# A change to a kernel

A Trainium2 kernel in raw Bass. Each change is traced through the code before it is run; then its result is given, and at the end why.

## The inputs

From the reference program:

~~~python
D_MODEL = 1024
BATCH = 1
SEQ = 512
DEPTH = 2
N_A_LAYERS = DEPTH // 2
N_B_LAYERS = DEPTH - N_A_LAYERS
EPS = 1e-6
CHUNK = 128
A_WIDTH = 2 * D_MODEL
A_GROUP_WIDTH = 256
A_GROUPS = A_WIDTH // A_GROUP_WIDTH
HEAD_DIM = 128
DILATED_GROUPS = ((128, 1), (512, 4), (2048, 16))
N_GROUPS = len(DILATED_GROUPS)
Q_HEADS_PER_GROUP = D_MODEL // HEAD_DIM
KV_HEADS_PER_GROUP = 2
Q_PER_KV = Q_HEADS_PER_GROUP // KV_HEADS_PER_GROUP
N_Q_HEADS = N_GROUPS * Q_HEADS_PER_GROUP
N_KV_HEADS = N_GROUPS * KV_HEADS_PER_GROUP
B_WIDTH = Q_HEADS_PER_GROUP * HEAD_DIM
BAND = 128
DEPTH_2 = 1
HEAD_DIM_2 = 64
FOX_HEADS = 8
DIFF_HEADS = 4
FOX_WIDTH = FOX_HEADS * HEAD_DIM_2
DIFF_WIDTH = DIFF_HEADS * 2 * HEAD_DIM_2
MIX_WIDTH = FOX_WIDTH + DIFF_WIDTH
IN_WIDTH = 3 * FOX_WIDTH + FOX_HEADS + 3 * DIFF_WIDTH
D_FF = ((8 * D_MODEL // 3 + 255) // 256) * 256
BLOCK_Q = 128
_drawn_inputs = setup_inputs
def setup_inputs(seed=0):
    out = dict(first_inputs(seed))
    for name, value in second_inputs(seed + 1).items():
        if name != "x":
            out[name + "_2"] = value
    return out
def setup_inputs(seed=0):
    import zlib
    import numpy as np
    out = dict(_drawn_inputs(seed))
    spreads = {}
    factors = {'a_ada_b': 8.0,
     'a_norm_g': 4.894,
     'a_sgu_g': 8.0,
     'a_b_spatial': 8.0,
     'kv_ada_b': 8.0,
     'kv_norm_g': 8.0,
     'k_norm_g': 8.0,
     'b_ada_b': 8.0,
     'b_norm_g': 8.0,
     'b_q_norm_g': 8.0,
     'ln1_g_2': 42.424,
     'ln2_g_2': 42.761,
     'b_f_2': 192.487,
     'fox_qk_g_2': 59.235,
     'diff_qk_g_2': 64.0,
     'diff_lam_2': 3.196,
     'diff_norm_g_2': 200.0}
    for name, (base, spread) in spreads.items():
        noise = np.random.default_rng([zlib.crc32(name.encode()), seed]).standard_normal(out[name].shape)
        drawn = base * np.exp(spread * noise) if base else spread * noise
        out[name] = __import__('jax').numpy.asarray(drawn.astype(out[name].dtype))
    for name, factor in factors.items():
        out[name] = (out[name] * factor).astype(out[name].dtype)
    return out
~~~

## The kernel

This version passes the check below. Parts that the changes do not touch are left out, as marked.

~~~python
import math
import numpy as np
import concourse.bass as bass
from concourse import mybir
from concourse.alu_op_type import AluOpType as ALU
F32 = mybir.dt.float32
F32R = mybir.dt.float32r
ACT = mybir.ActivationFunctionType
AX = mybir.AxisListType.X
P = 128
TOK = 512
TB = TOK // P
# ... lines 13 to 113 left out
def program(nc, d):
# ... lines 115 to 167 left out
    ones_r = at("ones_r", [P, P], take(4 * P), F32R)
    half_r = at("half_r", [P, P], take(4 * P), F32R)
    eps_tile = at("eps_tile", [P, 1], take(4, 32))
    ident, ones = consts[:, K_ID:K_ID + P], ones_r[:, :].bitcast(F32)
# ... lines 172 to 270 left out
    G = [nc.alloc_psum_tensor(f"acc{n}", [P, TOK], F32) for n in range(4)]
# ... lines 272 to 274 left out
    AD = nc.alloc_psum_tensor("ada", [P, TOK], F32)
    FIRST_KV = (G[2], G[3], T0, T1)
    X_BANK, Y_BANK, Z_BANK = (T0, T1), (NB, AD), (G[0], G[2])
    FIRST_V = ((G[0], T0, G[1], T1), (G[2], AD, G[3], NB))
# ... lines 279 to 293 left out
    mm_done, acc_freed, v_gelu_done = sem("mm_done"), sem("acc_freed"), sem("v_gelu_done")
# ... lines 295 to 367 left out
        before = sum(2 if kind == 2 else 1 for kind, qb in UNITS2[:u])
        return before, before % 2
    block = nc.Block()
    with block:
# ... lines 372 to 492 left out
        def _(pool):
# ... lines 494 to 507 left out
            nc.gpsimd.memset(ones_r[:, :].bitcast(F32), 1.0).then_inc(ones_ready, 1)
# ... lines 509 to 537 left out
        def _(act):
# ... lines 539 to 798 left out
            def fox_round(a):
                act.wait_ge(pv2_done, 12 * a + 12)
                nc.scalar.activation(m_hi[:, a, :], AD[:, :], ACT.Copy).then_inc(mhi_done, 1)
# ... lines 802 to 992 left out
        def _(dve):
# ... lines 994 to 1093 left out
            def shift_sum(i, n):
                dve.wait_ge(bias_done, i + 1)
                sums = AD[:, 0:2 * n].rearrange("p (h e) -> p h e", e=2)
                nc.vector.tensor_reduce(w_shift[:, 0:n], sums, AX, ALU.add).then_inc(bias_ready, 1)
            def rescale(n, acc, mm, dilate=False):
                dve.wait_ge(mm_done, mm)
# ... lines 1100 to 1103 left out
            def update_x(m, acc, gate, mm, n, dilate=False):
                dve.wait_ge(mm_done, mm)
# ... lines 1106 to 1266 left out
            def head_output(n, p):
                dve.wait_ge(pv_done, 4 * (n - 1))
                nc.vector.tensor_tensor(yb[:, :], z_b[p][:, :], AD[:, :], ALU.mult).then_inc(head_out, 1)
# ... lines 1270 to 1465 left out
            def fox_rest(a):
                dve.wait_ge(mhi_done, 2 * a + 1)
                nc.vector.tensor_tensor(m_lo[:, a, :], AD[:, :], f32(m_hi[:, a, :]), ALU.subtract).then_inc(mlo_done, 1)
# ... lines 1469 to 1757 left out
        def _(pe):
            def mm(out, lhsT, rhs, start, stop):
                return nc.tensor.matmul(out, lhsT, rhs, start=start, stop=stop)
            def split(out, parts, n, pieces):
                for kt in pieces:
                    a_hi, a_lo, b_hi, b_lo = parts(kt)
                    mm(out, a_hi, b_hi, kt == 0, False)
                    mm(out, a_hi, b_lo, False, False)
                    last = mm(out, a_lo, b_hi, False, kt == n - 1)
                return last
            def columns(out, par, half, kts, hi, lo_kt, pieces=None):
                n = 256 if kts <= KT else P
                wh = w_hi[par][:, 0:kts * n].rearrange("p (k n) -> p k n", k=kts)
                wl = w_lo[par][:, 0:kts * n].rearrange("p (k n) -> p k n", k=kts)
                for kt in pieces or range(kts):
                    a_hi, a_lo = wh[:, kt, P * half:P * half + P], wl[:, kt, P * half:P * half + P]
                    mm(out, a_hi, hi[:, kt, :], kt == 0, False)
                    mm(out, a_hi, lo_kt(kt), False, False)
                    last = mm(out, a_lo, hi[:, kt, :], False, kt == kts - 1)
                return last
            def h_lo_of(kt):
                return h_lo[:, kt, :]
            def rows(out, par, t, lo, n, pieces=range(KT), h=(h_hi, h_lo), w=(wv_hi, wv_lo)):
                wh = w[0][par][:, :].rearrange("p (k n) -> p k n", k=KT)
                wl = w[1][par][:, :].rearrange("p (k n) -> p k n", k=KT)
                s = slice(P * t, P * t + P)
                return split(out, lambda kt: (h[0][:, kt, s], h[1][:, kt, s], wh[:, kt, lo:lo + n], wl[:, kt, lo:lo + n]), KT, pieces)
            def chunk_ready(u, par):
                pe.wait_ge(lo_done, 2 * u + par - 1)
            def h_ready(e, kt):
                pe.wait_ge(hlo_done, 8 * e + kt + 1)
            def add_squares(k, norm, sq=sq):
                pe.wait_ge(sq_added, 6 * k + 6)
                pe.wait_ge(newton_done, norm)
                mm(NB[:, :], ones, sq_sum[:, :], True, False)
                pe.wait_ge(sq_ready, 8 * k + 8)
                mm(NB[:, :], ones, sq[1][:, :], False, True).then_inc(sum_done, 1)
            def xg_lo_of(m):
                return xg_lo[m][:, :]
            def shift_bias(i, par, halves, kts):
                pe.wait_ge(shift_ready, 2 * i + 2)
                wh = w_hi[par][:, :].rearrange("p (k n) -> p k n", k=KT)
                wl = w_lo[par][:, :].rearrange("p (k n) -> p k n", k=KT)
                for kt in kts:
                    for half in range(halves):
                        s, out = slice(P * half, P * half + P), AD[:, 2 * half:2 * half + 2]
                        mm(out, wh[:, kt, s], sh_pair[:, kt, :], (kt, half) == (0, 0), False)
                        last = mm(out, wl[:, kt, s], sh_pair[:, kt, :], False, (kt, half) == (KT - 1, halves - 1))
                if kts[-1] == KT - 1:
                    last.then_inc(bias_done, 1)
            def raw_chunk(i, w, halves, hi, lo_kt, freed, k, norm, sq=sq):
                chunk_ready(*divmod(w, 2))
                for half in range(halves):
                    pe.wait_ge(acc_freed, freed + half)
                for kt in range(KT):
                    pe.wait_ge(xglo_done, 8 * i + kt + 1)
                    for half in range(halves):
                        last = columns(G[half][:, :], w % 2, half, KT, hi, lo_kt, (kt,))
                        if kt == KT - 1:
                            last.then_inc(mm_done, 1)
                    if kt == 1:
                        add_squares(k, norm, sq)
                    if kt < 6:
                        shift_bias(i, w % 2, halves, ((0,), (1,), (2,), (3,), (4, 5), (6, 7))[kt])
            def stay_busy(n):
                for _ in range(n):
                    mm(AD[:, :], idle[:, 0:P], idle[:, :], True, True)
            pe.wait_ge(one_ready, 1)
            pe.wait_ge(c_loaded, 16)
            for n in range(2):
                mm(G[n][:, :], one_row[:, :], c_in[:, TOK * n:TOK * n + TOK], True, True).then_inc(c_spread_in, 1)
            pe.wait_ge(idle_ready, 1)
            stay_busy(6)
            pe.wait_ge(ones_ready, 1)
            for i in range(KT // 2):
                pe.wait_ge(sq_added, (1, 2, 4, 6)[i])
                last = mm(NB[:, :], ones, sq_first[2 * i][:, :], i == 0, i == KT // 2 - 1)
            last.then_inc(sum_done, 1)
            stay_busy(16)
            def v_pair(u, first=False):
                for par in range(2):
                    chunk_ready(u, par)
                    for hb in range(2):
                        ge(pe, v_gelu_done, 4 * u + 2 * par + hb - 3)
# ... lines 1842 to 1847 stand in the diff
            pe.wait_ge(csil_ready, 2)
            for kt in range(KT):
                pe.wait_ge(hx_done, kt + 1)
                if kt % 4 == 0:
                    pe.wait_ge(w_first_loaded[kt // 4], 32)
                for par in range(2):
                    for t in range(TB):
                        last = mm(FIRST_V[par][t][:, 0:256], h_full[:, kt, P * t:P * t + P], w_first[par][:, kt, :], kt == 0, kt == KT - 1)
                        if kt == KT - 1 and t % 2 == 1:
                            last.then_inc(mm_done, 1)
            def rows_late(out, par, t, n):
                wh = wv_hi[par][:, :].rearrange("p (k n) -> p k n", k=KT)
                wl = wv_lo[par][:, :].rearrange("p (k n) -> p k n", k=KT)
                s = slice(P * t, P * t + P)
                for kt in range(KT):
                    mm(out, h_hi[:, kt, s], wh[:, kt, 0:n], kt == 0, False)
                    mm(out, h_hi[:, kt, s], wl[:, kt, 0:n], False, False)
                for kt in range(KT):
                    h_ready(0, kt)
                    last = mm(out, h_lo[:, kt, s], wh[:, kt, 0:n], False, kt == KT - 1)
                return last
            v_pair(1, True)
            with pe.Fori(2, W_UZ // 2) as u:
                v_pair(u)
            def uz_pair(u):
                jj = 2 * u - W_UZ
                for par in range(2):
                    j = jj + par
                    chunk_ready(u, par)
                    if isinstance(u, int):
                        pe.wait_ge(v_gelu_done, 2 * (W_UZ - 2 + par) + 2)
                    else:
                        pe.wait_ge(acc_freed, 2 * j - 2)
                    for half in range(2):
                        columns(G[2 * par + half][:, :], par, half, KT, h_hi, h_lo_of).then_inc(mm_done, 1)
                    pe.wait_ge(v_staged, j + 1)
                    ge(pe, mix_freed, j - 1)
                    for c in range(TB):
                        mixed_c = mm((T0, T1)[par][:, P * c:P * c + P], v_stage[par][:, c, :], ws_t[:, u - W_UZ // 2, :], True, True)
                    mixed_c.then_inc(mix_done, 1)
            pe.wait_ge(ws_ready, 1)
            uz_pair(W_UZ // 2)
            with pe.Fori(W_UZ // 2 + 1, W_OUTA // 2) as u:
                uz_pair(u)
            def out_a(u, first=False):
                for par in range(2):
                    m = 2 * u - W_OUTA + par
                    chunk_ready(u, par)
                    pe.wait_ge(acc_freed, 4 * u + 2 * par - 18)
                    for piece in (range(KT), range(KT, AT - 2), range(AT - 2, AT)):
                        if first and par == 0:
                            pe.wait_ge(ylo_done, piece[-1] + 1)
                        last = columns(G[2 * par][:, :], par, 0, AT, y_hi, lambda kt: y_lo[:, :, P * kt:P * kt + P], piece)
                    last.then_inc(mm_done, 2)
            out_a(W_OUTA // 2, True)
            with pe.Fori(W_OUTA // 2 + 1, W_KV // 2) as u:
                out_a(u)
            def hk_lo_of(kt):
                return hk_lo[:, kt, :]
            def sum_squares(k, n, lhs, hi, lo):
                pe.wait_ge(qlo_ready, n)
                pe.wait_ge(newton_done, k)
                mm(NB[:, :], lhs[:, :], hi[:, :], True, False)
                mm(NB[:, :], lhs[:, :], lo[:, :], False, True).then_inc(sum_done, 1)
            def k_squares(c, half):
                sum_squares(N_K + 2 * c + half, 2 * c + half + 1, ones_r, sq_hi_k[half], sq_lo_k[half])
            for c in range(NKV // 2):
                w = W_KV + 2 * c
                if c == 0:
                    raw_chunk(0, w, 2, h_hi, h_lo_of, 2 * w - 19, 1, N_X1, sq_a)
                else:
                    if c == 1:
                        pe.wait_ge(key_lo_half, 1)
                    else:
                        chunk_ready(w // 2, 0)
                    for half in range(2):
                        pe.wait_ge(acc_freed, 2 * w + half - 19)
                        split_at = 2 if c == 1 else 4
                        columns(G[half][:, :], 0, half, KT, hk_hi, hk_lo_of, range(split_at))
                        if (c, half) == (1, 0):
# ... lines 1928 to 1955 left out
            def head(n, p, attend, project, prior):
# ... lines 1957 to 1990 left out
                def squares(mi):
                    sum_squares(k + mi, k + mi - N_Q + NKV + 1, ones_r, sq_hi_q, sq_lo_q)
                def scores(c):
# ... lines 1994 to 1999 left out
                    for b in (c - 1, c):
                        if b >= 0:
                            lo = P * (b - c + 1)
                            mm(bank[:, lo:lo + P], q_n[q][0][:, s], natural(k_t[:, q, :], b), True, True)
                    mm(bank[:, 256:384], q_n[q][1][:, s], k_t[:, 2 + q, s], True, True)
                    mm(bank[:, 384:512], q_n[q][2][:, s], k_t[:, 4 + q, s], True, True).then_inc(qk_done, 1)
                def spread_stats():
                    pe.wait_ge(apart_done, m + 1)
                    mm(T1[:, 0:64], spread, row_apart[:, :, :].rearrange("p c n -> p (c n)"), True, True).then_inc(spread_done, 1)
# ... lines 2009 to 2052 left out
            def values(m, q, c):
# ... lines 2054 to 2056 left out
                for n, (tile, lo) in enumerate(TURNS[c]):
                    weights = p_t[c % 2][:, P * n:P * n + P]
                    if c < 2:
                        last = mm(natural(AD[:, :], tile), v_b[:, tile - 1 + lo // P, P * q:P * q + P], weights, (c, n) == (0, 0), False)
                    else:
                        g = lo // P - 1
                        last = mm(AD[:, P * tile:P * tile + P], v_b[:, tile, P * (2 * g + q):P * (2 * g + q + 1)], weights, False, (c, n) == (3, 3))
# ... lines 2064 to 2120 left out
            def scores2(n):
# ... lines 2122 to 2126 left out
                for e in range(2):
# ... lines 2128 to 2130 left out
                    score = mm(G[2 + e][:, 0:(qb + 1) * P], qk[a % 2][kind][half, P * qb:P * qb + P], qk[a % 2][kind + 1][half, 0:(qb + 1) * P],
# ... lines 2132 to 2140 left out
            def values2(n):
# ... lines 2142 to 2153 left out
                for b in range(qb + 1):
                    s = slice(P * b, P * b + P)
                    if kind == 2:
                        last = mm(T1[:, q], v_2[a % 2][:, b, P:2 * P], pt_2[n % 3][:, s], b == 0, b == qb)
                    else:
                        for e in range(2):
                            half = slice(64 * e, 64 * e + 64)
                            last = mm(AD[half, q], v_2[a % 2][:, b, half], pt_2[(n - 1 + e) % 3][:, s], b == 0, b == qb)
# ... lines 2162 to 2184 left out
            for t in range(1, 5):
# ... lines 2186 to 2188 left out
                for u in range(12):
# ... lines 2190 to 2227 left out
                    if a >= 1 and u == (0 if project else 1):
                        head_squares(norm_d(a - 1), ones_r)
# ... lines 2230 to 2232 left out
            def last_values():
                head_squares(norm_d(3), ones_r)
# ... lines 2235 to 2396 left out
    ada = [mod_weights[name][:, P * j:P * j + P].T for name, j in MOD_COLUMNS]
# ... lines 2398 to 2404 left out
    arrays.update(weights=weights, ada=np.stack(ada[FIRST_MODS:]), ada_first=ada_first, vecs=np.concatenate(rows, axis=0).T, tiles=tiles, blocks=blocks,
                  x=src["x"][0].T.reshape(KT, P, TOK).transpose(1, 0, 2),
                  spatial=src["a_w_spatial"][0].transpose(2, 0, 1), forget=w_in_2[:, :, 1536:1544])
# ... lines 2408 to 2418 left out
~~~

## The check

Each version is built for the chip and then run in the instruction-level simulator with its race detector on. The run must end, and the outputs must be finite and agree with the reference within bounds. A version can fail by a data race, a semaphore race, a deadlock, NaN or inf, wrong values, a read of memory that it has not written, or a refusal by the build. The simulator fills memory that was never written with NaN and refuses most reads of bytes that still belong to an earlier tile.

## Change 1, to the kernel above

~~~diff
--- before.py
+++ after.py
@@ -1842,6 +1842,7 @@
                         for t in range(2):
                             if first and (par, hb, t) == (0, 0, 0):
                                 last = rows_late(G[0][:, 0:256], 0, 0, 256)
+                                mm(AD[:, 0:96], ones_r[:, :], ones_r[:, 0:96], True, True)
                             else:
                                 last = rows(G[2 * par + hb][:, 256 * t:256 * t + 256], par, 2 * hb + t, 0, 256)
                         last.then_inc(mm_done, 1)
~~~

### Trace

1. The diff has one hunk, in `v_pair`, on the branch `first and (par, hb, t) == (0, 0, 0)`. After `rows_late(G[0][:, 0:256], 0, 0, 256)` it adds `mm(AD[:, 0:96], ones_r[:, :], ones_r[:, 0:96], True, True)`. It touches PSUM bank `AD`, columns 0 to 95 on all 128 partitions, and reads `ones_r`. It carries no semaphore, and `last` still names the matmul of `rows_late`.

2. How often does it run? `v_pair(1, True)` is the only printed call with `first` true, and the branch is taken for one (par, hb, t). The matmul is therefore issued once, before the `Fori` over `u`.

3. Are the operands legal? `ones_r` is an F32R tile of [128, 128] in SBUF. The stationary operand has 128 columns and the moving operand has 96, giving an output of [128, 96] F32, or 384 bytes, inside one 2 KiB bank. `sum_squares` already takes `ones_r` as `lhs[:, :]`. This closes as legal.

4. Is `ones_r` written before this read? Pool runs `nc.gpsimd.memset(ones_r[:, :].bitcast(F32), 1.0).then_inc(ones_ready, 1)`. PE runs `pe.wait_ge(ones_ready, 1)` before the first sums, much earlier on the same queue. The bytes are ordered, and this closes.

5. Does the added line disturb a count? The line `last.then_inc(mm_done, 1)` follows the loop over t. At t = 1, `last` is rebound to the result of `rows(G[0][:, 256:512], ...)`. The increment stays on that later matmul, so `mm_done` keeps its values.

6. What does `AD` hold at this point? `FIRST_V = ((G[0], T0, G[1], T1), (G[2], AD, G[3], NB))`. Just before `v_pair(1, True)`, the first V matmuls write `FIRST_V[par][t][:, 0:256]`. For par 1, t 1 that is `AD[:, 0:256]`. So `AD` columns 0 to 255 hold live V results, and the new write covers 96 of them.

7. In which order are those results announced? At kt = 7, `mm_done` rises after each odd t: first for G0 and T0, second for G1 and T1, third for G2 and AD, fourth for G3 and NB. The consumer reports through `v_gelu_done`, four increments for this first pair. Its body is left out, but the waits of the next pair show the intended mapping.

8. Which waits stand before the added matmul? With u = 1, the line `ge(pe, v_gelu_done, 4 * u + 2 * par + hb - 3)` gives 1 for (0, 0), 2 for (0, 1), 3 for (1, 0) and 4 for (1, 1). The added matmul sits under (0, 0), so only `v_gelu_done >= 1` holds. That releases G0 with T0. The reuse of G2, which shares its announcement with AD, waits for 3, and that wait comes later on the PE queue.

9. Does another wait imply that AD was read? `chunk_ready(1, 0)` is `lo_done >= 1`, which concerns weight parts. Inside `rows_late`, `h_ready(0, kt)` waits for `hlo_done` up to 8, which concerns the low part of h. That input is independent of the gelu of V, and the name and structure of `rows_late` show it arriving during the first matmuls. The producers' queues are left out. No printed line makes either semaphore follow the third gelu.

10. Could timing alone hide it? `rows_late` issues 24 matmuls of 256 columns first, so the gelu may often have finished. Elapsed time is still not an order. The Trainium skill states that engines run in parallel and synchronize only through semaphores, and that a TensorE write meeting a ScalarE or VectorE read on one bank and quadrant is a `PSUM_COLLISION`. The read of `AD[:, 0:256]` and this write share the bank and every quadrant, as well as bytes.

11. Does the write harm later uses of `AD`? The next printed writer is `shift_bias`, on the same PE queue, whose first matmul has `start` true for (kt, half) = (0, 0). That clears the bits of the bank again (not its data), so no later matmul there adds onto what the added matmul wrote.

12. Weighing: the operands, the counts and later accumulation close. The write into `AD` under a wait of 1, where release needs 3, stays open. If it landed before the gelu, V would also be wrong (sums of ones, 128), but the unordered pair comes first under a race detector. The residual doubt is an unseen order through `hlo_done`. The forecast is a data race on the `AD` bank between the PE write and the gelu read.

Verdict before the run: it fails with a data race (chance of passing: 9 in 100).

### Result

The version failed with a data race.

~~~text
PsumBankConflict: PSUM bank conflict (core 0): PE WRITE(ada) and the earlier Activation READ(ada) both use PSUM bank 7, partitions 0-31, and nothing orders them: the earlier instruction is Activation instruction #41 and engine PE is only synchronized with Activation instructions through #32.
Prior Instruction I-983 : ACT Activation out=[dt.float32@v_112_set+2304:[[8192, 128], [1, 256]]] in=[dt.float32@ada_set:[[512, 128], [1, 256]], 0, 1, 0] func=ActivationFunctionType.Gelu_apprx_tanh  update:S[v_gelu_done]++1
Current Instruction I-6910 :  PE Matmult out=[dt.float32@ada_set:[[512, 128], [1, 96]]] in=[dt.float32r@ones_r_88_set:[[128, 128], [1, 96]], dt.float32r@ones_r_88_set:[[128, 128], [1, 128]]] start_tensor_calc=True stop_tensor_calc=True tile_size=(128, 128) tile_position=(0, 0) 
~~~

## Trying a fix

Steps 6 to 8 found it. The PE WRITE(ada) with [1, 96] columns is the added matmul; Activation #41, reading [1, 256] of ada and raising v_gelu_done, is the unordered gelu, since PE knows Activation only through #32. The matmul must follow v_gelu_done >= 3; moving it to (1, 0) uses the wait already there.

~~~diff
--- before.py
+++ after.py
@@ -1840,8 +1840,9 @@
                     for hb in range(2):
                         ge(pe, v_gelu_done, 4 * u + 2 * par + hb - 3)
+                        if first and (par, hb) == (1, 0):
+                            mm(AD[:, 0:96], ones_r[:, :], ones_r[:, 0:96], True, True)
                         for t in range(2):
                             if first and (par, hb, t) == (0, 0, 0):
                                 last = rows_late(G[0][:, 0:256], 0, 0, 256)
-                                mm(AD[:, 0:96], ones_r[:, :], ones_r[:, 0:96], True, True)
                             else:
                                 last = rows(G[2 * par + hb][:, 256 * t:256 * t + 256], par, 2 * hb + t, 0, 256)
~~~

At u = 1, (par, hb) = (1, 0), the existing wait is 4 + 2 + 0 - 3 = 3, the count that releases G2 and AD. The matmul still runs once, carries no increment and adds no wait, so no new deadlock can come from it. The residual risk is that the left-out consumer announces AD under another count, or that a left-out line uses the bank before shift_bias. Both seem unlikely, because message and printed waits agree. Chance of passing: 93 in 100.

The patched version passed the check.

The run confirms that the waits passed by (1, 0), where `v_gelu_done >= 3` stands directly before the moved matmul, order it after the gelu that reads `AD`. It does not part that wait from `chunk_ready(1, 1)`, which is also passed by then. The patched version was not run on a chip. The patch cures the fault and adds no wait. It gives up the matmul's place right behind `rows_late`. A `pe.wait_ge(v_gelu_done, 3)` before the line at its old place is another mend, untried, and would put PE's later matmuls of par 0 behind the third count as well.

## Why change 1 failed

Two engines' accesses to one PSUM bank and quadrant need a semaphore order between them, whichever columns they name. The rule comes from the message and from the Trainium skill's PSUM page, which calls a TensorE write against a ScalarE read there a collision. Before the change, no printed matmul of par 0 in this pair touched `AD`.

If the two overlapped, a chip would raise `PSUM_COLLISION` or give wrong data; not run on a chip.

The trace in hindsight. The forecast was right. Steps 6 to 8 decided it, and they hold. Recounted: the four waits are 1, 2, 3 and 4, and `rows_late` issues 8 × 2 + 8 = 24 matmuls. Step 7 rested on the left-out consumer body and step 9 on the left-out producers of `hlo_done` and `lo_done`; the message settles the latter, since none of the waits passed by then orders PE after the `AD` gelu. The message shows that this gelu updates `v_gelu_done`, though not by itself at which count; the pass of the patched version shows that the waits up to and including the wait of 3 are enough, which agrees with step 8.

To carry over. When a matmul is added into a PSUM bank that an earlier phase lent to other results, find the last access to that bank by each other engine, here the gelu's read, and check that a wait already passed on PE covers that access, not merely an access to another bank.
